# A change to a kernel

A Trainium2 kernel in Tile for eight cores. Each change is traced through the code before it is run; then its result is given, and at the end why.

## The inputs

From the reference program:

~~~python
D_MODEL = 2048
BATCH = 1
SEQ = 256
DEPTH = 2
HEAD_DIM = 128
ROT_DIM = HEAD_DIM // 4
ROPE_THETA = 500000.0
NORM_EPS = 1e-6
DIL_GROUPS = ((128, 1), (512, 4), (2048, 16))
A_SLOTS = D_MODEL // 512
A_HEADS = A_SLOTS * len(DIL_GROUPS)
A_WIDTH = A_SLOTS * HEAD_DIM
B_Q_HEADS = D_MODEL // 256
B_KV_HEADS = B_Q_HEADS // 4
B_HALF_WINDOW = 128
B_WIDTH = B_Q_HEADS * HEAD_DIM
C_HEADS = D_MODEL // 256
C_DK = 128
C_DV = 128
C_WIDTH = C_HEADS * C_DV
C_CHUNK = 64
N_BRANCHES = 3
SPLIT_SIZES = (
    3 * A_HEADS * HEAD_DIM,
    A_WIDTH,
    B_Q_HEADS * HEAD_DIM,
    B_KV_HEADS * HEAD_DIM,
    B_KV_HEADS * HEAD_DIM,
    B_WIDTH,
    C_HEADS * C_DK,
    C_HEADS * C_DK,
    C_HEADS * C_DK,
    C_HEADS * C_DV,
    C_WIDTH,
    N_BRANCHES * D_MODEL,
)
IN_COLS = sum(SPLIT_SIZES)
kernel_name = "hybrid_dilated_window_hgrn2_encoder"
_drawn_inputs = setup_float32
def setup_float32(seed: int = 0) -> dict:
    key = jax.random.key(0)
    ks = jax.random.split(key, 12)
    f32 = jnp.float32
    def dense(k, shape, fan_in):
        return jax.random.normal(k, shape, f32) * (fan_in ** -0.5)
    return {
        "x": jax.random.normal(ks[0], (BATCH, SEQ, D_MODEL), f32),
        "pre_norm": 1.0 + 0.05 * jax.random.normal(ks[1], (DEPTH, D_MODEL), f32),
        "post_norm": 1.0 + 0.05 * jax.random.normal(ks[2], (DEPTH, D_MODEL), f32),
        "w_in": dense(ks[3], (DEPTH, D_MODEL, IN_COLS), D_MODEL),
        "sink_logits": 0.5 * jax.random.normal(ks[4], (DEPTH, B_Q_HEADS), f32),
        "hgrn_lower_bounds": 0.5 * jax.random.normal(ks[5], (DEPTH, C_HEADS * C_DK), f32),
        "hgrn_norm": 1.0 + 0.05 * jax.random.normal(ks[6], (DEPTH, C_WIDTH), f32),
        "w_branch_a": dense(ks[7], (DEPTH, A_WIDTH, D_MODEL), A_WIDTH),
        "w_branch_b": dense(ks[8], (DEPTH, B_WIDTH, D_MODEL), B_WIDTH),
        "w_branch_c": dense(ks[9], (DEPTH, C_WIDTH, D_MODEL), C_WIDTH),
        "w_out": dense(ks[10], (DEPTH, D_MODEL, D_MODEL), D_MODEL),
    }
def setup_float32(seed=0):
    import zlib
    import numpy as np
    out = dict(_drawn_inputs(seed))
    spreads = {}
    factors = {'sink_logits': 8.0}
    for name, (base, spread) in spreads.items():
        noise = np.random.default_rng([zlib.crc32(name.encode()), seed]).standard_normal(out[name].shape)
        drawn = base * np.exp(spread * noise) if base else spread * noise
        out[name] = __import__('jax').numpy.asarray(drawn.astype(out[name].dtype))
    for name, factor in factors.items():
        out[name] = (out[name] * factor).astype(out[name].dtype)
    return out
def setup_inputs():
    return {k: jnp.asarray(v).astype(jnp.bfloat16) for k, v in setup_float32(0).items()}
~~~

## The kernel

This version passes the check below. Parts that the changes do not touch are left out, as marked.

~~~python
from contextlib import ExitStack
import numpy as np
import ml_dtypes
import concourse.bass as bass
from concourse import mybir
BF = mybir.dt.bfloat16
F32 = mybir.dt.float32
ACT = mybir.ActivationFunctionType
OP = mybir.AluOpType
AX = mybir.AxisListType
CORES = ("core_a", "core_b", "hbm")
GROUPS = [list(range(8))]
S = 256
D = 2048
EPS = 1e-6
SCALE = 128 ** -0.5
NEG = -1e30
FLOOR = 3e-5
C_BASE, KV_BASE = 7680, 6144
MERGE = 12800
def input_shard_spec():
    return {
        "x": (None, CORES, None),
        "w_branch_a": (None, None, CORES),
        "w_branch_b": (None, None, CORES),
        "w_branch_c": (None, None, CORES),
        "w_out": (None, CORES, None),
    }
def tables():
    t = np.arange(S)
    inv = 500000.0 ** (-np.arange(0, 32, 2, dtype=np.float32) / 32)
    ang = t[:, None].astype(np.float32) * inv[None, :]
    cos = np.concatenate([np.cos(ang), np.cos(ang)], 1).T
    sin = np.concatenate([-np.sin(ang), np.sin(ang)], 1).T
    n = np.arange(128)
    rope = np.zeros((2, 32, 2, 896), np.float32)
    mask = np.zeros((2, 128, 512), np.float32)
    for e in range(2):
        te = 2 * n + e
        for i, tab in enumerate((cos, sin)):
            rope[e, :, i, 0:640] = np.tile(tab[:, te], (1, 5))
            rope[e, :, i, 640:896] = tab
        mask[e, :, 0:256] = np.where(np.abs(te[:, None] - t[None, :]) <= 64, 0, NEG)
        mask[e, :, 256:384] = np.where((te[:, None] - te[None, :]) % 4 == 0, 0, NEG)
        mask[e, :, 384:512] = np.where((te[:, None] - te[None, :]) % 16 == 0, 0, NEG)
    maskb = np.where(np.abs(t[:, None] - t[None, :]) <= 128, 0, NEG)
    maskb = maskb.reshape(2, 128, 256).transpose(1, 0, 2)
    ident = np.eye(128)
    maskb = maskb.reshape(128, 512)
    p = np.arange(128)
    same = 2.0 * (p[:, None] // 8 == p[None, :] // 8).astype(np.float32)
    i = np.arange(128)
    sel = np.zeros((128, 4, 2, 128), np.uint16)
    s_, t_ = i[:, None], i[None, :]
    d16 = s_ // 16 == t_ // 16
    sel[:, 0] = (d16 & (t_ >= s_))[:, None]
    sel[:, 1] = (~d16 & (t_ > s_))[:, None]
    sel[:, 2] = (d16 & (t_ <= s_))[:, None]
    sel[:, 3] = (~d16 & (t_ < s_))[:, None]
    spans = np.zeros((128, 2, 6, 128), np.float32)
    spans[:, 0, 0] = s_ > t_
    spans[:, 0, 4] = s_ <= t_
    spans[:, 1, 0] = s_ >= t_
    spans[:, 1, 4] = s_ < t_
    for a, L in ((1, 64), (2, 32), (3, 16)):
        pair = s_ // (2 * L) == t_ // (2 * L)
        mid = t_ // (2 * L) * 2 * L + L
        first = t_ < mid
        spans[:, 0, a] = pair & np.where(first, (s_ > t_) & (s_ < mid), (s_ <= t_) & (s_ >= mid))
        spans[:, 1, a] = pair & np.where(first, (s_ >= t_) & (s_ < mid), (s_ < t_) & (s_ >= mid))
    mid = t_ // 16 * 16 + 7
    spans[:, 0, 5] = 1.0 * ((s_ <= t_) & (s_ > mid)) - 1.0 * ((s_ > t_) & (s_ <= mid))
    spans[:, 1, 5] = 1.0 * ((s_ >= t_) & (s_ < mid)) - 1.0 * ((s_ < t_) & (s_ >= mid))
    bf = ml_dtypes.bfloat16
    return (
        rope.astype(bf), mask.astype(bf), ident.astype(bf), maskb.astype(bf), same, sel, spans.astype(bf),
    )
def kernel(tc, ins, outs):
    nc = tc.nc
    pe, dve, act, pool, sp = nc.tensor, nc.vector, nc.scalar, nc.gpsimd, nc.sync
    out = outs[0]
    pid = sp.partition_id()
    hi = sp.snap(pid // 4)
    dhi = dve.snap(dve.partition_id() // 4)
    ahi = act.snap(act.partition_id() // 4)
    phi = pool.snap(pool.partition_id() // 4)
    plo = pe.snap((pe.partition_id() % 2) * 4)
    rope_t, mask_t, ident_t, maskb_t, same_t, sel_t, spans_t = (
        nc.inline_tensor(t, name=f"tab{i}") for i, t in enumerate(tables())
    )
    with ExitStack() as st:
        cp = st.enter_context(tc.sbuf_pool(name="const", bufs=1))
        wp = st.enter_context(tc.sbuf_pool(name="wts", bufs=1))
        hp = st.enter_context(tc.sbuf_pool(name="act", bufs=1))
        pp = st.enter_context(tc.psum_pool(name="psum", bufs=8))
        def ps(tag, shape, dt=F32):
            return pp.tile(shape, dt, tag="ps", name=tag)
        x = cp.tile([128, 2, 256], F32, name="x")
        xb = hp.tile([128, 2, 256], BF, tag="c4", name="xb")
        sp.dma_start(out=xb[:], in_=ins["x"][0].rearrange("(h j) (q f) -> (j q) h f", h=2, q=8))
        neghalf = cp.tile([128, 4], F32, name="neghalf")
        pool.memset(neghalf[:], -0.5)
        same = cp.tile([128, 128], F32, name="same")
        act.dma_start(out=same[:], in_=same_t[:])
        gains = cp.tile([128, 2, 2, 256], BF, name="gains")
        def load_gain(l, i, eng=sp):
            g = ins[("pre_norm", "post_norm")[i]][l : l + 1, :].rearrange("o (q f) -> o q f", q=8)
            eng.dma_start(out=gains[:, l, i, :], in_=g.to_broadcast([16, 8, 256]))
        ident_ = cp.tile([128, 128], BF, name="ident")
        warm = cp.tile([128, 1], F32, name="warm")
        act.activation(warm[:], neghalf[:, 0:1], ACT.Square)
        load_gain(0, 0, act)
        act.dma_start(out=ident_[:], in_=ident_t[:])
        ident = ident_[:]
        maskb = cp.tile([128, 512], BF, name="maskb")
        maska = cp.tile([128, 512], BF, name="maska")
        ropea = cp.tile([32, 2, 896], BF, name="ropea")
        sel = cp.tile([128, 4, 2, 128], mybir.dt.uint16, name="sel")
        spans = cp.tile([128, 2, 6, 128], BF, name="spans")
        lbr = cp.tile([128, 2], BF, name="lbr")
        hgr = cp.tile([128, 2], BF, name="hgr")
        skr = cp.tile([128, 2], BF, name="skr")
        def load_spans():
            sp.dma_start(out=spans[:], in_=spans_t[:])
            sp.dma_start(out=ropea[:], in_=rope_t[bass.ds(hi, 1), :, :, :].rearrange("o p i n -> p (o i) n"))
        def load_masks():
            sp.dma_start(out=sel[:], in_=sel_t[:])
            sp.dma_start(out=maskb[:], in_=maskb_t[:])
            sp.dma_start(out=maska[:], in_=mask_t[bass.ds(hi, 1), :, :].rearrange("o p n -> p (o n)"))
        def load_vectors():
            for l in range(2):
                sp.dma_start(out=lbr[:, l : l + 1], in_=ins["hgrn_lower_bounds"][l, bass.ds(pid * 128, 128)].rearrange("(p o) -> p o", o=1))
                sp.dma_start(out=hgr[:, l : l + 1], in_=ins["hgrn_norm"][l, bass.ds(pid * 128, 128)].rearrange("(p o) -> p o", o=1))
                sp.dma_start(out=skr[:, l : l + 1], in_=ins["sink_logits"][l : l + 1, bass.ds(pid, 1)].to_broadcast([128, 1]))
        z = cp.tile([128, 2, 3, 128], BF, name="z")
        pool.memset(z[:], 0.0)
        coef = cp.tile([128, 2, 2], F32, name="coef")
        sinks = cp.tile([128, 2], F32, name="sinks")
        hgain = cp.tile([128, 2], F32, name="hgain")
        def prep_consts():
            dve.memset(coef[:, 0, :], 0.5)
            d = cp.tile([128, 1], F32, name="lbd")
            dve.tensor_tensor(d[:], lbr[:, 1:2], lbr[:, 0:1], OP.subtract)
            th = cp.tile([128, 1], F32, name="lbt")
            act.activation(th[:], d[:], ACT.Tanh, scale=0.5)
            dve.tensor_scalar(coef[:, 1, 0:1], th[:], -0.25, 0.25, OP.mult, OP.add)
            dve.tensor_scalar(coef[:, 1, 1:2], th[:], 0.25, 0.75, OP.mult, OP.add)
            dve.tensor_copy(sinks[:], skr[:])
            dve.tensor_copy(hgain[:], hgr[:])
        W = [{}, {}]
# ... lines 151 to 157 left out
        for b in range(3):
            col[f"wm{b}"] = sp.snap(pid * 256 + (MERGE + b * D))
        shape = {"w0": (16, 512), "w1": (16, 512), "w2": (16, 512), "wkv": (16, 128)}
        shape.update({f"wm{b}": (16, 256) for b in range(3)})
        shape.update(wa=(4, 256), wb=(8, 256), wc=(8, 256), wo=(2, 2048))
        files = {"wa": "w_branch_a", "wb": "w_branch_b", "wc": "w_branch_c", "wo": "w_out"}
        def load(l, name, step, ks=None, gate=None, ns=None):
            k, n = shape[name]
            if name not in W[l]:
                W[l][name] = wp.tile([128, k, n], BF, tag=name, name=name)
            t = W[l][name]
            lo, hi_ = ks or (0, k)
            na, nb = ns or (0, n)
            if gate is not None:
                dve.tensor_copy(t[0:1, lo:hi_, na : na + 1].rearrange("p k o -> p (k o)"), gate[:, 0 : hi_ - lo])
            v = ins[files[name]][l].rearrange("(k p) n -> p k n", p=128) if name in files else wv[l]
            for i in range(lo, hi_, step):
                c = v[:, i : i + step, :] if name in files else v[:, i : i + step, bass.ds(col[name] + na, nb - na)]
                sp.dma_start(out=t[:, i : i + step, na:nb], in_=c)
        st4 = cp.tile([128, 2, 3, 4], F32, name="st4")
        pool.memset(st4[:], 0.0)
        pool.memset(st4[:, :, 2, 0:2], D * EPS / 8)
        def busy(n):
            t = ps("warm", [128, 256])
            for _ in range(n):
                pe.matmul(t[:], ident, z[:, 0, 0:2, :].rearrange("p a n -> p (a n)"), start=True, stop=True)
        big = hp.tile([128, 4, 8, 256], BF, tag="big", name="big")
        XT = [big[:, 2 * l : 2 * l + 2] for l in range(2)]
        XV = [t.rearrange("p h r (k j) -> p h k r j", k=16) for t in XT]
        XF = [t.rearrange("p h r (k j) -> p k r h j", k=16) for t in XT]
        XK = [t.rearrange("p h r (k j) -> p r h k j", k=16) for t in XT]
        def normed(l, h, r):
            xn = hp.tile([128, 256], BF, tag="xn", bufs=2, name="xn")
            dve.scalar_tensor_tensor(xn[:], x[:, h, :], r, gains[:, l, 0, :], OP.mult, OP.mult)
            return xn
        def send_x(l, h, xn, cc, sem):
            tr = ps("tr", [128, 2, 128], BF)
            for c in range(2):
                pe.transpose(tr[:, c, :], xn[:, c * 128 : (c + 1) * 128], ident)
            send = hp.tile([128, 256], BF, tag="send", bufs=2, name="send")
            sv = send[:].rearrange("p (q c j) -> p c j q", q=8, c=2)
            act.copy(sv, tr[:].rearrange("p c (j q) -> p c j q", q=8))
            inc = cc.remote_dma_broadcast_einops(XT[l][:, h], send[:], remote_sem=cc.sems[sem], repeat="R p f -> S p R f")
            cc.wait_inc(cc.sems[sem], inc, acquire=[XT[l][:, h]])
            return send
        def begin(l):
            w = W[l]
            s_ = [hp.tile([128, 8, 256], BF, tag="s", bufs=2, name=f"s{i}") for i in range(2)]
            pr = {}
            def half_blocks(i, h, ns, ks=range(16)):
                for n in ns:
                    if n % 2 == 0 and 0 in ks:
                        pr[i, h] = ps("proj", [128, 2, 128])
                    for k in ks:
                        pe.matmul(pr[i, h][:, n % 2, :], w[f"w{i}"][:, k, n * 128 : (n + 1) * 128], XV[l][:, h, k], start=k == 0, stop=k == 15)
                    if n % 2 and 15 in ks:
                        half_evac(i, h, n // 2)
            def half_evac(i, h, m):
                sv = s_[i][:].rearrange("p n (s h j) -> p h n s j", h=2, j=16)
                act.copy(sv[:, h, 2 * m : 2 * m + 2], pr[i, h][:].rearrange("p n (s j) -> p n s j", j=16))
                if h == 1:
                    dve.tensor_copy(s_[i][:, 2 * m + 4 : 2 * m + 6, :], s_[i][:, 2 * m : 2 * m + 2, :])
            def chunked(i, hs):
                sv = s_[i][:].rearrange("p n (s h j) -> p h n s j", h=2, j=16)
                t = {(h, n): ps("proj", [128, 128]) for h in hs for n in range(4)}
                for k0 in (0, 8):
                    for h in hs:
                        for k in range(k0, k0 + 8):
                            for n in range(4):
                                pe.matmul(t[h, n][:], w[f"w{i}"][:, k, n * 128 : (n + 1) * 128], XV[l][:, h, k], start=k == 0, stop=k == 15)
                for h in hs:
                    for n in range(4):
                        src = t[h, n][:].rearrange("p (s j) -> p s j", j=16)
                        if n % 2:
                            dve.tensor_copy(sv[:, h, n], src)
                        else:
                            act.copy(sv[:, h, n], src)
                    if h == 1:
                        dve.tensor_copy(s_[i][:, 4:8, :], s_[i][:, 0:4, :])
            def half(i, h):
                half_blocks(i, h, (0, 1, 2, 3))
            def third(m, ns, h=None, ks=range(16)):
                for n in ns:
                    if (m, "r3") not in pr:
                        pr[m, "r3"] = ps("proj", [128, 2, 256])
                    o = (2 * m + n) * 128
                    dst, src = pr[m, "r3"][:, n, :], XF[l]
                    if h is not None:
                        dst, src = dst.rearrange("p (r h j) -> p h r j", h=2, j=16)[:, h], XV[l][:, h]
                    for k in ks:
                        pe.matmul(dst, w["w2"][:, k, o : o + 128], src[:, k], start=k == 0, stop=k == 15)
                return pr[m, "r3"]
            return s_, half_blocks, half, chunked, third
        def layer(l, cc, ev, begun):
# ... lines 252 to 254 left out
            def exchange(i):
                inc = cc.remote_dma_broadcast_einops(
                    r_[i], s_[i][:].rearrange("p s n -> p (s n)"), remote_sem=cc.sems[i], rearrange="R p (S f) -> S p R f"
                )
                cc.wait_inc(cc.sems[i], inc, acquire=[r_[i]])
            pay = hp.tile([128, 640], BF, tag="pay", name="pay")
            def gather(i, lo, hi_):
                src = pay[:, lo:hi_]
                inc = cc.remote_dma_broadcast_einops(ev[i][:], src, remote_sem=cc.sems[4 + i], repeat="R p f -> S p R f")
                cc.wait_inc(cc.sems[4 + i], inc, acquire=[ev[i][:]])
            tm = hp.tile([128, 3, 2, 256], BF, tag="tm", name="tm")
            pm = {}
            def merge(b, h, cs=(0, 1), ks=range(16)):
                if 0 in cs and 0 in ks:
                    pm[b, h] = ps("proj", [128, 2, 128])
                for c in cs:
                    for k in ks:
                        pe.matmul(pm[b, h][:, c, :], w[f"wm{b}"][:, k, c * 128 : (c + 1) * 128], XV[l][:, h, k], start=k == 0, stop=k == 15)
            def merge_gate(b, h):
                act.activation(tm[:, b, :, h * 128 : (h + 1) * 128], pm[b, h][:], ACT.Tanh, scale=0.5)
            def kv_round():
                pk = ps("o", [128, 128])
                xk = XK[l][:, bass.ds(plo, 4), :, :, :].rearrange("p r h k j -> p k r h j")
                for k in range(16):
                    pe.matmul(pk[:], w["wkv"][:, k, :], xk[:, k], start=k == 0, stop=k == 15)
                skv = hp.tile([128, 128], BF, tag="skv", name="skv")
                act.copy(skv[:], pk[:])
                inc = cc.remote_dma_broadcast_einops(RKV[:], skv[:], remote_sem=cc.sems[3], repeat="R p f -> S p R f")
                cc.wait_inc(cc.sems[3], inc, acquire=[RKV[:]])
                return skv
            if l == 0:
                chunked(0, (0, 1))
            else:
                half_round(0, 1)
            exchange(0)
            if l == 0:
                load(l, "w2", 8, gate=s_[0][0:1, 7, 0:16], ns=(0, 256))
                load(l, "wkv", 8)
                load_spans()
                chunked(1, (0,))
            else:
                load(l, "wm0", 8, gate=s_[0][0:1, 7, 0:16])
# ... lines 297 to 299 left out
            c4 = hp.tile([128, 4, 256], BF, tag="c4", name="c4")
            dve.tensor_copy(c4[:], r_[0].rearrange("p (f u) n -> p f u n", u=2)[:, :, bass.ds(dhi, 1), :].rearrange("p f u n -> p f (u n)"))
            f = hp.tile([128, 2, 256], F32, tag="f", name="f")
            act.activation(f[:], c4[:, 1:3, :], ACT.Tanh, scale=0.5)
            thq = hp.tile([128, 256], BF, tag="thq", name="thq")
            act.activation(thq[:], c4[:, 0, :], ACT.Tanh, scale=0.5)
            if l == 1:
                half_blocks(1, 1, (2, 3))
            dve.tensor_scalar(f[:], f[:], coef[:, l, 0:1], coef[:, l, 1:2], OP.mult, OP.add)
            fc = hp.tile([128, 2, 256], F32, tag="fc", name="fc")
            dve.tensor_scalar_max(fc[:], f[:], FLOOR)
            lf = hp.tile([128, 2, 256], BF, tag="lf", name="lf")
# ... lines 312 to 322 left out
            kk = hp.tile([128, 2, 256], BF, tag="kk", name="kk")
            dve.tensor_scalar(kk[:], f[:], -1.0, 1.0, OP.mult, OP.add)
            qc = hp.tile([128, 256], BF, tag="qc", name="qc")
            dve.scalar_tensor_tensor(qc[:], thq[:], 1.0, c4[:, 0, :], OP.add, OP.mult)
            s_.append(hp.tile([128, 8, 256], BF, tag="s", bufs=2, name="s2"))
            pr = {}
            def evac(m):
                act.copy(s_[2][:, 2 * m : 2 * m + 2, :], pr[m][:])
                dve.tensor_copy(s_[2][:, 2 * m + 4 : 2 * m + 6, :], s_[2][:, 2 * m : 2 * m + 2, :])
            if l == 0:
                blocks(0, (0,))
                skv = kv_round()
                load(l, "wm0", 8, gate=skv[0:1, 0:16])
                load_masks()
                load(l, "wm1", 8)
            else:
                blocks(0, (0,), 1)
                blocks(0, (1,), None, range(10))
            trl = ps("tr", [128, 2, 2, 128], BF)
            for d in range(2):
                for c in range(2):
                    pe.transpose(trl[:, d, c, :], lf[:, d, c * 128 : (c + 1) * 128], ident)
            cs = hp.tile([128, 4096], BF, tag="so", name="cs")
            lfT = cs[:, 3584:4096].rearrange("p (d c n) -> p d c n", d=2, c=2)
            dve.tensor_copy(lfT, trl[:])
            pr[0] = blocks(0, (1,), None, range(10 if l else 0, 16))
            el = cs[:, 0:2560].rearrange("p (d a n) -> p d a n", d=2, a=5)
            eqk = cs[:, 2560:3584].rearrange("p (i d n) -> p i d n", i=2, d=2)
            def far_decays(d):
                for c in range(2):
                    e = ps("sc", [128, 4, 128])
                    pe.matmul(e[:].rearrange("p a n -> p (a n)"), lfT[:, d, c, :], spans[:, d, c : c + 4, :].rearrange("p a n -> p (a n)"), start=True, stop=True)
                    act.activation(el[:, d, c : c + 4, c * 128 : (c + 1) * 128], e[:], ACT.Exp)
            def near_decays():
                g = ps("o", [128, 2, 2, 128])
                for d in range(2):
                    for c in range(2):
                        pe.matmul(g[:, d, c, :], lfT[:, d, c, :], spans[:, d, 5, :], start=True, stop=True)
                for i in range(2):
                    act.activation(eqk[:, i], g[:].rearrange("p d c n -> p d (c n)"), ACT.Exp, scale=1.0 - 2.0 * i)
            def decayed(d):
                eng = (dve, pool)[d]
                eng.tensor_tensor(eqk[:, 0, d], eqk[:, 0, d], qc[:], OP.mult)
                eng.tensor_tensor(eqk[:, 1, d], eqk[:, 1, d], kk[:, d, :], OP.mult)
                src = (kk[:, d, :], qc[:]) if d == 0 else (qc[:], kk[:, d, :])
                for c, a in enumerate(src):
                    t = el[:, d, 4 * c, c * 128 : (c + 1) * 128]
                    dve.tensor_tensor(t, t, a[:, c * 128 : (c + 1) * 128], OP.mult)
                for i, L in ((1, 64), (2, 32), (3, 16)):
                    v = lambda t: t.rearrange("p (n u l) -> p u n l", u=2, l=L)
                    for u in range(2):
                        t = v(el[:, d, i, :])[:, u]
                        dve.tensor_tensor(t, t, v(src[u])[:, u], OP.mult)
            def scores(d):
                far = ps("sc", [128, 2, 128])
                near = ps("sc", [128, 2, 128])
                for t in range(2):
                    o = t * 128
                    pe.matmul(near[:, t, :], eqk[:, 1, d, o : o + 128], eqk[:, 0, d, o : o + 128], start=True, stop=True)
                    m = el[:, d, 3, o : o + 128]
                    pe.matmul(far[:, t, :], m, m, start=True, stop=True)
                for i, L in ((2, 32), (1, 64)):
                    for n in range(128 // L):
                        a, b = 2 * L * n, 2 * L * n + L
                        ks, qs = (a, b) if d == 0 else (b, a)
                        dst = far[ks % 128 : ks % 128 + L, a // 128, qs % 128 : qs % 128 + L]
                        pe.matmul(dst, el[:, d, i, ks : ks + L], el[:, d, i, qs : qs + L], start=True, stop=True)
                ends = (el[:, d, 0, 0:128], el[:, d, 4, 128:256])
                end = ps("sc", [128, 128])
                pe.matmul(end[:], ends[d], ends[1 - d], start=True, stop=True)
                return near, far, end
            def select(d, near, far, end):
                dve.copy_predicated(z[:, d, 0:2, :], sel[:, 2 * d], near[:])
                dve.copy_predicated(z[:, d, 0:2, :], sel[:, 2 * d + 1], far[:])
            def swapped(t):
                sw = hp.tile([32, 512], BF, tag="swap", bufs=2, name="swap")
                dve.stream_shuffle(sw[:, 0 : t.shape[-1]], t, [(d + 16) % 32 for d in range(32)])
                return sw
            def rotate(t, cos, sin, u, sw):
                n = t.shape[-1]
                v = lambda a: a.rearrange("p (u n) -> p u n", u=u)
                b = hp.tile([32, 512], BF, tag="rotb", bufs=2, name="rotb")
                pool.tensor_tensor(v(b[:, 0:n]), v(t), cos, OP.mult)
                dve.tensor_tensor(v(sw[:, 0:n]), v(sw[:, 0:n]), sin, OP.mult)
                dve.tensor_tensor(t, sw[:, 0:n], b[:, 0:n], OP.add)
            def half(src, reg=dhi):
                return src.rearrange("p r (n e) -> p r n e", e=2)[:, :, :, bass.ds(reg, 1)].rearrange("p r n e -> p r (n e)")
            def picked(t, n, m, reg):
                return t.rearrange("p (f u) n -> p f u n", u=2)[:, n : n + m, bass.ds(reg, 1), :].rearrange("p f u n -> p f (u n)")
            def operands(t, m):
                v = RKV[:].rearrange("p (q m) n -> p q m n", q=2)[:, bass.ds(phi, 1), m : m + 2, :].rearrange("p q m n -> p (q m) n")
                pool.tensor_copy(t.rearrange("p (m n) -> p m n", m=2), v)
            r2, r3 = r_[1], r_[2]
            rb = hp.tile([128, 512], BF, tag="rb", name="rb")
            vbT = hp.tile([128, 256], BF, tag="vbT", name="vbT")
            ra = hp.tile([128, 896], BF, tag="ra", name="ra")
            far_decays(0)
            near_decays()
            pool.tensor_copy(ra[:, 640:896], r2[:, 3, :])
            dve.tensor_copy(ra[:, 0:384].rearrange("p (r n) -> p r n", r=3), half(r2[:, 0:3, :]))
            dve.tensor_copy(ra[:, 384:640].rearrange("p (r n) -> p r n", r=2), half(r2[:, 4:6, :]))
            pool.tensor_copy(rb[:, 0:256].rearrange("p (o n) -> p o n", o=1), picked(r2, 3, 1, phi))
            operands(rb[:, 256:512], 0)
            nat = [ropea[:, i : i + 1, 640:896].to_broadcast([32, 2, 256]) for i in range(2)]
            parts = [(ra[0:32, o : o + m], ropea[:, 0:1, o : o + m], ropea[:, 1:2, o : o + m], 1) for o, m in ((0, 512), (512, 384))]
            parts.append((rb[0:32, :], nat[0], nat[1], 2))
            sw = [swapped(p[0]) for p in parts[:2]]
            decayed(0)
            blocks(1, (0,))
            evac(0)
            far_decays(1)
            for p, t in zip(parts, sw):
                rotate(*p, t)
            rotate(*parts[2], swapped(parts[2][0]))
            operands(vbT[:], 2)
            z0 = scores(0)
            act.copy(z[:, 0, 2, :], z0[2][:])
            pr[1] = blocks(1, (1,))
            decayed(1)
# ... lines 442 to 444 left out
            if l == 0:
                load(l, "wm2", 8, gate=s_[2][0:1, 7, 0:16])
                load(l, "wb", 8)
                load(l, "wc", 8)
            sb = ps("o", [128, 2, 256])
            for i in range(2):
                pe.matmul(sb[:, i, :], rb[:, i * 128 : (i + 1) * 128], rb[:, 256:512], start=True, stop=True)
            sa = ps("sc", [128, 512])
            for o, n, q, k in ((0, 256, 0, 640), (256, 128, 128, 384), (384, 128, 256, 512)):
                pe.matmul(sa[:, o : o + n], ra[:, q : q + 128], ra[:, k : k + n], start=True, stop=True)
            trv = ps("tr", [128, 2, 2, 128], BF)
            for i in range(2):
                pe.transpose(trv[:, 0, i, :], vbT[:, i * 128 : (i + 1) * 128], ident)
                pe.transpose(trv[:, 1, i, :], c4[:, 3, i * 128 : (i + 1) * 128], ident)
            vbc = hp.tile([128, 2, 2, 128], BF, tag="vbc", name="vbc")
            act.copy(vbc[:], trv[:])
            vb, vc = vbc[:, 0], vbc[:, 1]
            mx = hp.tile([128, 2], F32, tag="mx", name="mx")
            smb = hp.tile([128, 2, 256], F32, tag="f", name="smb")
            for i in range(2):
                dve.tensor_tensor_reduce(
                    smb[:, i, :], sb[:, i, :], maskb[:, i * 256 : i * 256 + 256], SCALE, sinks[:, l : l + 1], OP.add, OP.max, mx[:, i : i + 1]
                )
            nmx = hp.tile([128, 2], F32, tag="nmx", name="nmx")
            dve.tensor_scalar_mul(nmx[:], mx[:], -1.0)
            pbm = hp.tile([128, 2, 256], BF, tag="pbm", name="pbm")
            den = hp.tile([128, 2], F32, tag="den", name="den")
            for i in range(2):
                act.activation(pbm[:, i, :], smb[:, i, :], ACT.Exp, bias=nmx[:, i : i + 1], accum_out=den[:, i : i + 1])
            es = hp.tile([128, 2], F32, tag="es", name="es")
            act.activation(es[:], mx[:], ACT.Exp, bias=sinks[:, l : l + 1], scale=-1.0)
            merge(0, 0, (0,))
            z1 = scores(1)
            merge(0, 0, (1,))
            act.copy(z[:, 1, 2, :], z1[2][:])
            select(1, *z1)
            mxa = hp.tile([128, 1], F32, tag="mxa", name="mxa")
            sma = hp.tile([128, 512], F32, tag="fc", name="sma")
            dve.tensor_tensor_reduce(sma[:], sa[:], maska[:], SCALE, NEG, OP.add, OP.max, mxa[:])
            dve.tensor_scalar_mul(mxa[:], mxa[:], -1.0)
            dve.tensor_tensor(den[:], den[:], es[:], OP.add)
            dve.reciprocal(den[:], den[:])
            for i in range(2):
                dve.tensor_scalar_mul(pbm[:, i, :], pbm[:, i, :], den[:, i : i + 1])
            first8, last8 = range(8), range(8, 16)
            oc = ps("o", [128, 2, 128])
            for t, terms in enumerate((((0, 0, 0), (1, 0, 0), (1, 2, 1)), ((0, 2, 0), (0, 1, 1), (1, 1, 1)))):
                for i, (d, blk, sb_) in enumerate(terms):
                    pe.matmul(oc[:, t, :], z[:, d, blk, :], vc[:, sb_, :], start=i == 0, stop=i == 2)
            ssc = hp.tile([128, 2], F32, tag="ssc", name="ssc")
            junk = hp.tile([128, 256], BF, tag="sq", name="junk")
            for t in range(2):
                act.activation(junk[:, 0:128], oc[:, t, :], ACT.Square, accum_out=ssc[:, t : t + 1])
            msc = hp.tile([128, 2], F32, tag="msc", name="msc")
            dve.tensor_scalar(msc[:], ssc[:], 1.0 / 128, 4 * EPS, OP.mult, OP.add)
            rsc = hp.tile([128, 2], F32, tag="rsc", name="rsc")
            pool.tensor_tensor(rsc[:], msc[:], neghalf[:, 0:2], OP.pow)
            thg = hp.tile([128, 2, 256], BF, tag="thg", name="thg")
            act.activation(thg[:], picked(r3, 2, 2, ahi), ACT.Tanh, scale=0.5)
            va12 = hp.tile([128, 3, 128], BF, tag="va12", name="va12")
# ... lines 505 to 510 left out
            ptb = hp.tile([128, 2, 256], BF, tag="ptb", name="ptb")
            act.copy(ptb[:], trp[:].rearrange("p a b c -> p a (b c)"))
            pa = hp.tile([128, 512], BF, tag="pa", name="pa")
            dna = hp.tile([128, 1], F32, tag="dna", name="dna")
# ... lines 515 to 518 left out
            gbc = hp.tile([128, 2, 256], BF, tag="gbc", name="gbc")
            dve.tensor_tensor(gbc[:], thg[:], picked(r3, 2, 2, dhi), OP.mult)
            on = hp.tile([128, 2, 128], BF, tag="on", name="on")
# ... lines 522 to 537 left out
            va = hp.tile([128, 4, 128], BF, tag="va", name="va")
            act.copy(va[:], trv[:])
            tha = hp.tile([128, 128], BF, tag="tha", name="tha")
# ... lines 541 to 547 left out
            pta = hp.tile([128, 4, 128], BF, tag="pta", name="pta")
            dve.tensor_copy(pta[:], trp[:])
            ga = hp.tile([128, 128], BF, tag="ga", name="ga")
# ... lines 551 to 568 left out
            def rest(b, cs=(0, 1), ks=range(16)):
                merge(b, 1, cs, ks)
                if 1 in cs and 15 in ks:
                    merge_gate(b, 1)
            return tm, rest
        def tail(l, ev, tm, rest, cc, rs, after):
# ... lines 575 to 577 left out
            yT = hp.tile([128, 2, 2, 128], BF, tag="yT", name="yT")
            py = {}
            def products(h, c, bs=(1, 2, 0)):
                cs = slice(c * 128, (c + 1) * 128)
                if 1 in bs:
                    py[h, c] = ps("o", [128, 3, 128])
                for b in bs:
                    wt, n = (("wa", 4), ("wb", 8), ("wc", 8))[b]
                    for i in range(n):
                        src = eva[:, i, h] if b == 0 else evb[:, i, b - 1, h]
                        pe.matmul(py[h, c][:, b, :], w[wt][:, i, cs], src, start=i == 0, stop=i == n - 1)
            yp = {}
            def gated(h, c):
                yp[h, c] = hp.tile([128, 3, 128], F32, tag="yp", bufs=2, name="yp")
                dve.scalar_tensor_tensor(yp[h, c][:], tm[:, :, c, h * 128 : (h + 1) * 128], 1.0, py[h, c][:], OP.add, OP.mult)
            def added(h, c, eng=dve):
                t = yp[h, c]
                eng.tensor_tensor(t[:, 0, :], t[:, 0, :], t[:, 1, :], OP.add)
                eng.tensor_tensor(yT[:, c, h, :], t[:, 0, :], t[:, 2, :], OP.add)
            so = hp.tile([128, 2, 2, 1024], BF, tag="so", name="so")
# ... lines 598 to 669 left out
        def row_sums(l, h, rs, both):
            og = hp.tile([128, 256], F32, tag="og", bufs=2, name="og")
            sq = hp.tile([128, 256], BF, tag="sq", name="sq")
            po = [ps("tr", [128, 128]) for u in range(2)]
            for u in range(2):
                fs = slice(u * 128, (u + 1) * 128)
                for r in range(8):
                    pe.matmul(po[u][:], ident, rs[:, h, u, r, :], start=r == 0, stop=r == 7)
                act.activation(sq[:, fs], po[u][:], ACT.Square, accum_out=st4[:, h, u, 0:1])
                dve.tensor_tensor(og[:, fs], po[u][:], gains[:, l, 1, fs], OP.mult)
                if both:
                    sq3 = hp.tile([128, 128], BF, tag="sq3", bufs=2, name="sq3")
                    dve.scalar_tensor_tensor(sq3[:], x[:, h, fs], 2.0, og[:, fs], OP.mult, OP.mult, accum_out=st4[:, h, u, 2:3])
            if both:
                for u in range(2):
                    fs = slice(u * 128, (u + 1) * 128)
                    act.activation(sq[:, fs], og[:, fs], ACT.Square, accum_out=st4[:, h, u, 3:4])
            return og
        def joined(h, lo, hi_):
            n = hi_ - lo
            tot = ps("sc", [128, 3, 4])
            pe.matmul(tot[:, :, 0:n], same[:], st4[:, h, :, lo:hi_], start=True, stop=True)
            ts = hp.tile([128, 4], F32, tag="ts", bufs=4, name="ts")
            dve.tensor_reduce(ts[:, 0:n], tot[:, :, 0:n].rearrange("p u n -> p n u"), AX.X, OP.add)
            return ts
        def post_scale(h):
            ts = joined(h, 0, 1)
            r = hp.tile([128, 1], F32, tag="rs", bufs=4, name="rs")
            pool.tensor_tensor(r[:], ts[:, 0:1], neghalf[:, 0:1], OP.pow)
            return r
        def next_stats(h):
            return joined(h, 1, 4)
        def next_scale(r, ts):
            t2 = hp.tile([128, 2], F32, tag="t2", bufs=2, name="t2")
            dve.scalar_tensor_tensor(t2[:, 0:1], ts[:, 2:3], r[:], ts[:, 1:2], OP.mult, OP.add)
            dve.scalar_tensor_tensor(t2[:, 1:2], t2[:, 0:1], r[:], ts[:, 0:1], OP.mult, OP.add)
            r2 = hp.tile([128, 1], F32, tag="rs", bufs=4, name="rs")
            pool.tensor_tensor(r2[:], t2[:, 1:2], neghalf[:, 0:1], OP.pow)
            return r2[:]
        def residual(h, og, r):
            dve.scalar_tensor_tensor(x[:, h, :], og[:], r[:], x[:, h, :], OP.mult, OP.add)
        RCV = hp.tile([128, 8, 256], BF, tag="r2", name="r2")
        RKV = hp.tile([128, 8, 128], BF, tag="rkv", name="rkv")
        ev = [hp.tile([128, 8, n], BF, tag=f"ev{n}", name=f"ev{n}") for n in (128, 512)]
# ... lines 714 to 716 left out
        load(0, "w0", 4, (0, 8))
        sq = hp.tile([128, 256], BF, tag="sq", name="sq")
        dve.tensor_copy(x[:], xb[:])
        for h in range(2):
            act.activation(sq[:], xb[:, h, :], ACT.Square, accum_out=st4[:, h, 0, 1:2])
            if h == 0:
                act.mul(gains[:, 0, 0, :], gains[:, 0, 0, :], 64.0)
        xn = []
        for h in range(2):
            tot = ps("sc", [128, 3])
            pe.matmul(tot[:], same[:], st4[:, h, :, 1], start=True, stop=True)
            ts = hp.tile([128, 4], F32, tag="ts", bufs=4, name="ts")
            dve.tensor_reduce(ts[:, 0:1], tot[:], AX.X, OP.add)
            r0 = hp.tile([128, 1], F32, tag="rs", bufs=4, name="rs")
            pool.tensor_tensor(r0[:], ts[:, 0:1], neghalf[:, 0:1], OP.pow)
            xn.append(r0)
        busy(2)
        xn = [normed(0, h, xn[h][:]) for h in range(2)]
        for h in range(2):
            snd = send_x(0, h, xn[h], cc, h)
        busy(10)
        act.activation(warm[:], neghalf[:, bass.ds(ahi, 1)], ACT.Square)
        first_gather.__exit__(None, None, None)
        load(0, "w0", 4, (8, 16), snd[0:1, 0:16])
        load_vectors()
# ... lines 742 to 744 left out
        for l in range(2):
# ... lines 746 to 748 left out
            rs = hp.tile([128, 2, 2, 8, 128], BF, tag="rsd", name="rsd")
# ... lines 750 to 772 left out
            else:
                ov = out[0].rearrange("(r h j) (q f) -> h (j q) r f", h=2, j=16, q=8)
                with tc.collective(replica_groups=GROUPS, shared_outs=[rs[:], XT[0]], sems=7) as cc:
# ... lines 776 to 778 left out
                    def finish(h, us):
                        xo = hp.tile([128, 256], BF, tag="xn", bufs=2, name="xo")
                        dve.scalar_tensor_tensor(xo[:], ogs[h][:], rr[h][:], x[:, h, :], OP.mult, OP.add)
                        for pr_, sem in us:
                            inc = cc.remote_dma_broadcast_einops(XT[0][pr_, h], xo[pr_, :], remote_sem=cc.sems[sem], repeat="R p f -> S p R f")
                            cc.wait_inc(cc.sems[sem], inc, acquire=[XT[0][pr_, h]])
                    def after(i):
# ... lines 786 to 791 left out
                        else:
                            t = XT[0][0:1, 0, 7, 0:1]
                            dve.tensor_copy(t, t)
                            sp.dma_start(out=ov[0], in_=XT[0][:, 0])
                            busy(12)
                            ogs[1] = row_sums(1, 1, rs, False)
                            rr[1] = post_scale(1)
                            us = [(slice(0, 64), 5), (slice(64, 128), 6)]
                            finish(1, us)
                            for pr_, _ in us:
                                sp.dma_start(out=ov[1][pr_], in_=XT[0][pr_, 1])
                    tail(1, ev, tm, rest, cc, rs, after)
~~~

## The check

Each version is built for the chip and then run in the instruction-level simulator with its race detector on. The run must end, and the outputs must be finite and agree with the reference within bounds. A version can fail by a data race, a semaphore race, a deadlock, NaN or inf, wrong values, a read of memory that it has not written, or a refusal by the build. The simulator fills memory that was never written with NaN and refuses most reads of bytes that still belong to an earlier tile. Tile gives a tile its slot at its first write; tiles of one tag take their slots in the order in which the code first writes them, while other ready work may be reordered; a deadlock over slots is found when the kernel is built.

## Change 1, to the kernel above

~~~diff
--- before.py
+++ after.py
@@ -34,29 +34,29 @@
     sin = np.concatenate([-np.sin(ang), np.sin(ang)], 1).T
     n = np.arange(128)
     rope = np.zeros((2, 32, 2, 896), np.float32)
-    mask = np.zeros((2, 128, 512), np.float32)
+    mask = np.zeros((2, 128, 1024), np.float32)
     for e in range(2):
         te = 2 * n + e
         for i, tab in enumerate((cos, sin)):
             rope[e, :, i, 0:640] = np.tile(tab[:, te], (1, 5))
             rope[e, :, i, 640:896] = tab
-        mask[e, :, 0:256] = np.where(np.abs(te[:, None] - t[None, :]) <= 64, 0, NEG)
-        mask[e, :, 256:384] = np.where((te[:, None] - te[None, :]) % 4 == 0, 0, NEG)
-        mask[e, :, 384:512] = np.where((te[:, None] - te[None, :]) % 16 == 0, 0, NEG)
-    maskb = np.where(np.abs(t[:, None] - t[None, :]) <= 128, 0, NEG)
+        mask[e, :, 0:256] = np.where(np.abs(te[:, None] - t[None, :]) > 64, 1, 0)
+        mask[e, :, 256:384] = np.where((te[:, None] - te[None, :]) % 4 != 0, 1, 0)
+        mask[e, :, 384:512] = np.where((te[:, None] - te[None, :]) % 16 != 0, 1, 0)
+    maskb = np.where(np.abs(t[:, None] - t[None, :]) > 128, 1, 0)
     maskb = maskb.reshape(2, 128, 256).transpose(1, 0, 2)
     ident = np.eye(128)
-    maskb = maskb.reshape(128, 512)
+    mask[:, :, 512:] = maskb.reshape(128, 512)
     p = np.arange(128)
     same = 2.0 * (p[:, None] // 8 == p[None, :] // 8).astype(np.float32)
     i = np.arange(128)
-    sel = np.zeros((128, 4, 2, 128), np.uint16)
+    sel = np.zeros((128, 4, 128), np.uint16)
     s_, t_ = i[:, None], i[None, :]
     d16 = s_ // 16 == t_ // 16
-    sel[:, 0] = (d16 & (t_ >= s_))[:, None]
-    sel[:, 1] = (~d16 & (t_ > s_))[:, None]
-    sel[:, 2] = (d16 & (t_ <= s_))[:, None]
-    sel[:, 3] = (~d16 & (t_ < s_))[:, None]
+    sel[:, 0] = d16 & (t_ >= s_)
+    sel[:, 1] = ~d16 & (t_ > s_)
+    sel[:, 2] = d16 & (t_ <= s_)
+    sel[:, 3] = ~d16 & (t_ < s_)
     spans = np.zeros((128, 2, 6, 128), np.float32)
     spans[:, 0, 0] = s_ > t_
     spans[:, 0, 4] = s_ <= t_
@@ -73,7 +73,7 @@
     spans[:, 1, 5] = 1.0 * ((s_ >= t_) & (s_ < mid)) - 1.0 * ((s_ < t_) & (s_ >= mid))
     bf = ml_dtypes.bfloat16
     return (
-        rope.astype(bf), mask.astype(bf), ident.astype(bf), maskb.astype(bf), same, sel, spans.astype(bf),
+        rope.astype(bf), mask.astype(np.int8), ident.astype(bf), same, sel, spans.astype(np.int8),
     )
 def kernel(tc, ins, outs):
     nc = tc.nc
@@ -85,7 +85,7 @@
     ahi = act.snap(act.partition_id() // 4)
     phi = pool.snap(pool.partition_id() // 4)
     plo = pe.snap((pe.partition_id() % 2) * 4)
-    rope_t, mask_t, ident_t, maskb_t, same_t, sel_t, spans_t = (
+    rope_t, mask_t, ident_t, same_t, sel_t, spans_t = (
         nc.inline_tensor(t, name=f"tab{i}") for i, t in enumerate(tables())
     )
     with ExitStack() as st:
@@ -100,33 +100,39 @@
         sp.dma_start(out=xb[:], in_=ins["x"][0].rearrange("(h j) (q f) -> (j q) h f", h=2, q=8))
         neghalf = cp.tile([128, 4], F32, name="neghalf")
         pool.memset(neghalf[:], -0.5)
+        ident_ = cp.tile([128, 128], BF, name="ident")
+        pool.dma_start(out=ident_[:], in_=ident_t[:])
+        ident = ident_[:]
+        st4 = cp.tile([128, 2, 3, 4], F32, name="st4")
+        pool.memset(st4[:], 0.0)
+        pool.memset(st4[:, :, 2, 0:2], D * EPS / 8)
         same = cp.tile([128, 128], F32, name="same")
         act.dma_start(out=same[:], in_=same_t[:])
         gains = cp.tile([128, 2, 2, 256], BF, name="gains")
         def load_gain(l, i, eng=sp):
             g = ins[("pre_norm", "post_norm")[i]][l : l + 1, :].rearrange("o (q f) -> o q f", q=8)
             eng.dma_start(out=gains[:, l, i, :], in_=g.to_broadcast([16, 8, 256]))
-        ident_ = cp.tile([128, 128], BF, name="ident")
         warm = cp.tile([128, 1], F32, name="warm")
         act.activation(warm[:], neghalf[:, 0:1], ACT.Square)
         load_gain(0, 0, act)
-        act.dma_start(out=ident_[:], in_=ident_t[:])
-        ident = ident_[:]
-        maskb = cp.tile([128, 512], BF, name="maskb")
-        maska = cp.tile([128, 512], BF, name="maska")
+        masks = cp.tile([128, 1024], BF, name="masks")
+        maska, maskb = masks[:, 0:512], masks[:, 512:1024]
         ropea = cp.tile([32, 2, 896], BF, name="ropea")
-        sel = cp.tile([128, 4, 2, 128], mybir.dt.uint16, name="sel")
+        sel = cp.tile([128, 4, 128], mybir.dt.uint16, name="sel")
         spans = cp.tile([128, 2, 6, 128], BF, name="spans")
         lbr = cp.tile([128, 2], BF, name="lbr")
         hgr = cp.tile([128, 2], BF, name="hgr")
         skr = cp.tile([128, 2], BF, name="skr")
         def load_spans():
-            sp.dma_start(out=spans[:], in_=spans_t[:])
+            s8 = hp.tile([128, 1536], mybir.dt.int8, tag="ev512", name="s8")
+            sp.dma_start(out=s8[:], in_=spans_t[:].rearrange("p d a n -> p (d a n)"))
+            pool.tensor_copy(spans[:].rearrange("p d a n -> p (d a n)"), s8[:])
+            m8 = hp.tile([128, 1024], mybir.dt.int8, tag="rsd", name="m8")
+            sp.dma_start(out=m8[:], in_=mask_t[bass.ds(hi, 1), :, :].rearrange("o p n -> p (o n)"))
+            pool.tensor_scalar_mul(masks[:], m8[:], NEG)
             sp.dma_start(out=ropea[:], in_=rope_t[bass.ds(hi, 1), :, :, :].rearrange("o p i n -> p (o i) n"))
-        def load_masks():
+        def load_selects():
             sp.dma_start(out=sel[:], in_=sel_t[:])
-            sp.dma_start(out=maskb[:], in_=maskb_t[:])
-            sp.dma_start(out=maska[:], in_=mask_t[bass.ds(hi, 1), :, :].rearrange("o p n -> p (o n)"))
         def load_vectors():
             for l in range(2):
                 sp.dma_start(out=lbr[:, l : l + 1], in_=ins["hgrn_lower_bounds"][l, bass.ds(pid * 128, 128)].rearrange("(p o) -> p o", o=1))
@@ -174,13 +180,10 @@
             for i in range(lo, hi_, step):
                 c = v[:, i : i + step, :] if name in files else v[:, i : i + step, bass.ds(col[name] + na, nb - na)]
                 sp.dma_start(out=t[:, i : i + step, na:nb], in_=c)
-        st4 = cp.tile([128, 2, 3, 4], F32, name="st4")
-        pool.memset(st4[:], 0.0)
-        pool.memset(st4[:, :, 2, 0:2], D * EPS / 8)
         def busy(n):
-            t = ps("warm", [128, 256])
+            t = ps("warm", [128, 128])
             for _ in range(n):
-                pe.matmul(t[:], ident, z[:, 0, 0:2, :].rearrange("p a n -> p (a n)"), start=True, stop=True)
+                pe.matmul(t[:], ident, ident, start=True, stop=True)
         big = hp.tile([128, 4, 8, 256], BF, tag="big", name="big")
         XT = [big[:, 2 * l : 2 * l + 2] for l in range(2)]
         XV = [t.rearrange("p h r (k j) -> p h k r j", k=16) for t in XT]
@@ -289,8 +292,8 @@
             exchange(0)
             if l == 0:
                 load(l, "w2", 8, gate=s_[0][0:1, 7, 0:16], ns=(0, 256))
+                load_spans()
                 load(l, "wkv", 8)
-                load_spans()
                 chunked(1, (0,))
             else:
                 load(l, "wm0", 8, gate=s_[0][0:1, 7, 0:16])
@@ -333,7 +336,7 @@
                 blocks(0, (0,))
                 skv = kv_round()
                 load(l, "wm0", 8, gate=skv[0:1, 0:16])
-                load_masks()
+                load_selects()
                 load(l, "wm1", 8)
             else:
                 blocks(0, (0,), 1)
@@ -392,17 +395,21 @@
                 pe.matmul(end[:], ends[d], ends[1 - d], start=True, stop=True)
                 return near, far, end
             def select(d, near, far, end):
-                dve.copy_predicated(z[:, d, 0:2, :], sel[:, 2 * d], near[:])
-                dve.copy_predicated(z[:, d, 0:2, :], sel[:, 2 * d + 1], far[:])
+                dve.copy_predicated(z[:, d, 0:2, :], sel[:, 2 * d : 2 * d + 1, :].to_broadcast([128, 2, 128]), near[:])
+                dve.copy_predicated(z[:, d, 0:2, :], sel[:, 2 * d + 1 : 2 * d + 2, :].to_broadcast([128, 2, 128]), far[:])
             def swapped(t):
                 sw = hp.tile([32, 512], BF, tag="swap", bufs=2, name="swap")
                 dve.stream_shuffle(sw[:, 0 : t.shape[-1]], t, [(d + 16) % 32 for d in range(32)])
                 return sw
-            def rotate(t, cos, sin, u, sw):
+            def cosines(t, cos, sin, u):
                 n = t.shape[-1]
                 v = lambda a: a.rearrange("p (u n) -> p u n", u=u)
                 b = hp.tile([32, 512], BF, tag="rotb", bufs=2, name="rotb")
                 pool.tensor_tensor(v(b[:, 0:n]), v(t), cos, OP.mult)
+                return b
+            def rotate(t, cos, sin, u, sw, b):
+                n = t.shape[-1]
+                v = lambda a: a.rearrange("p (u n) -> p u n", u=u)
                 dve.tensor_tensor(v(sw[:, 0:n]), v(sw[:, 0:n]), sin, OP.mult)
                 dve.tensor_tensor(t, sw[:, 0:n], b[:, 0:n], OP.add)
             def half(src, reg=dhi):
@@ -421,19 +428,21 @@
             pool.tensor_copy(ra[:, 640:896], r2[:, 3, :])
             dve.tensor_copy(ra[:, 0:384].rearrange("p (r n) -> p r n", r=3), half(r2[:, 0:3, :]))
             dve.tensor_copy(ra[:, 384:640].rearrange("p (r n) -> p r n", r=2), half(r2[:, 4:6, :]))
-            pool.tensor_copy(rb[:, 0:256].rearrange("p (o n) -> p o n", o=1), picked(r2, 3, 1, phi))
-            operands(rb[:, 256:512], 0)
             nat = [ropea[:, i : i + 1, 640:896].to_broadcast([32, 2, 256]) for i in range(2)]
             parts = [(ra[0:32, o : o + m], ropea[:, 0:1, o : o + m], ropea[:, 1:2, o : o + m], 1) for o, m in ((0, 512), (512, 384))]
             parts.append((rb[0:32, :], nat[0], nat[1], 2))
+            cb = [cosines(*p) for p in parts[:2]]
+            pool.tensor_copy(rb[:, 0:256].rearrange("p (o n) -> p o n", o=1), picked(r2, 3, 1, phi))
+            operands(rb[:, 256:512], 0)
             sw = [swapped(p[0]) for p in parts[:2]]
+            for p, t, b in zip(parts, sw, cb):
+                rotate(*p, t, b)
+            cb = cosines(*parts[2])
             decayed(0)
             blocks(1, (0,))
             evac(0)
             far_decays(1)
-            for p, t in zip(parts, sw):
-                rotate(*p, t)
-            rotate(*parts[2], swapped(parts[2][0]))
+            rotate(*parts[2], swapped(parts[2][0]), cb)
             operands(vbT[:], 2)
             z0 = scores(0)
             act.copy(z[:, 0, 2, :], z0[2][:])
@@ -467,20 +476,20 @@
                 )
             nmx = hp.tile([128, 2], F32, tag="nmx", name="nmx")
             dve.tensor_scalar_mul(nmx[:], mx[:], -1.0)
+            merge(0, 0, (0,))
+            z1 = scores(1)
+            merge(0, 0, (1,))
+            act.copy(z[:, 1, 2, :], z1[2][:])
             pbm = hp.tile([128, 2, 256], BF, tag="pbm", name="pbm")
             den = hp.tile([128, 2], F32, tag="den", name="den")
             for i in range(2):
                 act.activation(pbm[:, i, :], smb[:, i, :], ACT.Exp, bias=nmx[:, i : i + 1], accum_out=den[:, i : i + 1])
             es = hp.tile([128, 2], F32, tag="es", name="es")
             act.activation(es[:], mx[:], ACT.Exp, bias=sinks[:, l : l + 1], scale=-1.0)
-            merge(0, 0, (0,))
-            z1 = scores(1)
-            merge(0, 0, (1,))
-            act.copy(z[:, 1, 2, :], z1[2][:])
             select(1, *z1)
             mxa = hp.tile([128, 1], F32, tag="mxa", name="mxa")
             sma = hp.tile([128, 512], F32, tag="fc", name="sma")
-            dve.tensor_tensor_reduce(sma[:], sa[:], maska[:], SCALE, NEG, OP.add, OP.max, mxa[:])
+            dve.tensor_tensor_reduce(sma[:], sa[:], maska, SCALE, NEG, OP.add, OP.max, mxa[:])
             dve.tensor_scalar_mul(mxa[:], mxa[:], -1.0)
             dve.tensor_tensor(den[:], den[:], es[:], OP.add)
             dve.reciprocal(den[:], den[:])
@@ -717,10 +726,9 @@
         load(0, "w0", 4, (0, 8))
         sq = hp.tile([128, 256], BF, tag="sq", name="sq")
         dve.tensor_copy(x[:], xb[:])
+        dve.tensor_scalar_mul(gains[:, 0, 0, :], gains[:, 0, 0, :], 64.0)
         for h in range(2):
             act.activation(sq[:], xb[:, h, :], ACT.Square, accum_out=st4[:, h, 0, 1:2])
-            if h == 0:
-                act.mul(gains[:, 0, 0, :], gains[:, 0, 0, :], 64.0)
         xn = []
         for h in range(2):
             tot = ps("sc", [128, 3])
@@ -730,11 +738,11 @@
             r0 = hp.tile([128, 1], F32, tag="rs", bufs=4, name="rs")
             pool.tensor_tensor(r0[:], ts[:, 0:1], neghalf[:, 0:1], OP.pow)
             xn.append(r0)
-        busy(2)
+        busy(4)
         xn = [normed(0, h, xn[h][:]) for h in range(2)]
         for h in range(2):
             snd = send_x(0, h, xn[h], cc, h)
-        busy(10)
+        busy(20)
         act.activation(warm[:], neghalf[:, bass.ds(ahi, 1)], ACT.Square)
         first_gather.__exit__(None, None, None)
         load(0, "w0", 4, (8, 16), snd[0:1, 0:16])
@@ -793,7 +801,7 @@
                             t = XT[0][0:1, 0, 7, 0:1]
                             dve.tensor_copy(t, t)
                             sp.dma_start(out=ov[0], in_=XT[0][:, 0])
-                            busy(12)
+                            busy(24)
                             ogs[1] = row_sums(1, 1, rs, False)
                             rr[1] = post_scale(1)
                             us = [(slice(0, 64), 5), (slice(64, 128), 6)]
~~~

### Trace

1. Hunks in order.
 - `tables()`: the mask becomes 0/1, shape (2,128,1024), with the old `maskb` in columns 512:1024; `sel` shrinks to (128,4,128); mask and spans ship as int8; the separate `maskb` table goes.
 - Head: `ident_` is loaded by `pool.dma_start`; `st4` and its memsets move up; `masks` is one bf16 [128,1024] tile with two slices.
 - `load_spans` stages through `s8` (tag "ev512") and `m8` (tag "rsd"), then converts on Pool. `load_masks` becomes `load_selects`.
 - `busy` multiplies ident by ident into [128,128].
 - `load_spans` moves ahead of the "wkv" load.
 - `select` broadcasts `sel`.
 - `rotate` is split into `cosines` and `rotate`, and reordered.
 - `merge(0,0)`, `scores(1)` and one `act.copy` move above the two Exp calls.
 - The gains scale moves to DVE; busy counts double.

2. Does int8 lose any value? The spans entries are differences of products with 0 or 1. In row 5, `(s_ <= t_) & (s_ > mid)` and `(s_ > t_) & (s_ <= mid)` exclude each other, so the entries are -1, 0 and 1. The mask is 0 or 1, inverted to mark forbidden positions: `> 64`, `% 4 != 0`, `% 16 != 0`, `> 128`. All are exact in int8 and in bf16.

3. `pool.tensor_scalar_mul(masks[:], m8[:], NEG)`: 1 × -1e30 gives the same bf16 value as the old table, and 0 × -1e30 gives -0.0, which adds as zero. The Trainium skill's GPSIMD page has ordinary elementwise work computed in fp32, so -1e30 is not forced into an integer. Both operands lie in SBUF, which Pool may reach. No infinity is made: the old sums already held -1e30.

4. Shapes. `maskb.reshape(2,128,256).transpose(1,0,2)` then `.reshape(128,512)` fills `mask[:, :, 512:]`, broadcast over e. On chip, `maskb[:, i*256 : i*256+256]` slices an AP at columns 512+256i: i=0 reads 512:768, i=1 reads 768:1024. `maska` covers 0:512, and the call passes `maska` without `[:]`. `s8` is [128,1536] = 2·6·128, matching the rearranged `spans_t`. `m8` is [128,1024], matching one e of `mask_t`. The unpacking has six names for six returned tables, in the same order: rope, mask, ident, same, sel, spans. DMA source and destination are both int8, so no cast is asked of the SP queue.

5. Who writes spans and masks before their first read? `load_spans()` runs at l==0 only, straight after `exchange(0)` and the w2 load. `far_decays(0)` reads spans much later in the code, `sb`'s reduction reads `maskb` and `sa`'s reads `maska`, all after the Pool conversions, so Tile attaches RAW waits. Layer 1 reuses the constants. `ropea` is still loaded there.

6. Can the staging tiles take the slots? Tag "rsd" has bufs=1 and 8192 bytes for `rs`; `m8` needs 1024. `rs` is made in the layer loop and received in the tail, after `m8`'s only reader, so the order is m8, rs(0), rs(1), and m8 ends with a local Pool op. Tag "ev512" also has one 8192-byte slot. The printed write of `ev[1]` is `remote_dma_broadcast_einops(ev[i][:], src, ...)` inside `gather`, after `pay` is filled. The printed write of `s8` is the DMA in `load_spans`, much earlier. By first writes the order is s8 then ev[1], and s8 is released after `pool.tensor_copy(spans...)`, which waits on one local load. No cycle in those lines.

7. Could a peer write `ev[1]` while this core still reads `s8`? And would opening the layer's collective with ev among its outputs claim the slot before `s8`, leaving `s8` waiting on a tile that lives into layer 1? The lines that open that collective (746 to 748) are left out, and the Trainium skill does not say when a collective claims its outputs. This stays an unresolved risk, a deadlock if it is real; it is not shown by a printed line.

8. Pool queue. The new Pool copies wait on SP loads, which stand behind the gated w2 load. That gate reads `s_[0]`, filled by local matmuls and copies. Nothing in that chain needs a later Pool instruction, so Pool stalls and resumes. The Pool `ident` load is a plain SWDGE copy, legal, and precedes every reader of `ident`.

9. `busy`: ident is bf16 [128,128] for both operands, the output is fp32 [128,128], 512 bytes of one bank, never read. `z` is still zeroed by `pool.memset(z[:], 0.0)`, so the unselected entries hold zeros.

10. `select`: `sel[:, 2*d : 2*d+1, :].to_broadcast([128,2,128])` gives rows 0 and 1 for d=0, and 2 and 3 for d=1. The old table repeated the same data over its axis of 2, so the predicate is equal. It is a zero-step free dimension on a read; three dimensions fit.

11. Rotation. Tag "rotb", bufs=2: cb[0] and cb[1] take the slots. The third `cosines` needs cb[0] back; its last reader is `rotate(*parts[0], ...)`, now issued before it. "swap" runs likewise: two tiles, both read by the two rotates, then the third `swapped`. Does a cosine read rotated data? Parts 0 and 1 cover ra[0:512] and ra[512:896], disjoint; `cosines` and `swapped` read them before the in-place `dve.tensor_tensor(t, ...)`. All of ra is written by the three copies above. For rb, both halves are written by Pool before `cosines(*parts[2])`, and `swapped(parts[2][0])` is evaluated before the rotate that writes rb. The u=2 views are [32,2,256] on both sides. The values are unchanged.

12. Moved block. No PSUM tile lies among the Exp and `es` lines, so the first-write order of tag "ps" stays pm, near, far, end. ACT's `act.copy(z[:, 1, 2, :], z1[2][:])` now stands before the Exps and waits for PE. PE needs slots freed by readers that stand earlier in the code, such as `select(0, *z0)` on DVE. It does not need the Exps, which read `smb` in SBUF. `pbm` and `den` are consumed only after the moved lines. The ring closes nowhere.

13. Gains. `dve.tensor_scalar_mul(gains[:, 0, 0, :], ..., 64.0)` comes after `load_gain(0, 0, act)` and before `normed`, which reads it; scaling by a power of two is exact in bf16. The `st4` memsets now come earlier but still precede every `accum_out` into it. The new const sizes do not grow: masks 2048 bytes equals the two old ones, and sel falls from 2048 to 1024 bytes.

14. Weighing: no fault follows from the printed lines. The riskiest new access is `s8` in the "ev512" slot, closed as far as printed by `pool.tensor_copy(spans..., s8[:])`, its only reader, long before `gather` first writes `ev[1]`. If the hidden collective claims ev at its opening, a slot deadlock at build would be met first. The forecast is a pass, with that reservation.

Verdict before the run: it passes the check (chance of passing: 64 in 100).

### Result

The version deadlocked.

~~~text
concourse.bass_interp.DeadlockException: Deadlock detected!
Tile s8_399 (needed by I-400, InstDMACopy from kernel.py::128) is waiting for a slot of tag 'ev512' of pool 'act' (bufs=1); all of that tag's slots are held by ev512_148.
If the tiles on a line above must be live at the same time, raise bufs= for their tag or give some of them another tag.
Core 0, ins I-401, InstTensorCopy from kernel.py::129 deadlocked waiting for instruction I-400, InstDMACopy from kernel.py::128 to complete in instruction I-401
Core 0, ins I-403, InstDMACopy from kernel.py::131 deadlocked waiting for instruction I-400, InstDMACopy from kernel.py::128 to start in instruction I-403
Core 0, ins I-404, InstTensorScalarPtr from kernel.py::132 deadlocked waiting for instruction I-403, InstDMACopy from kernel.py::131 to complete in instruction I-404
Core 0, ins I-404, InstTensorScalarPtr from kernel.py::132 deadlocked waiting for instruction I-401, InstTensorCopy from kernel.py::129 to start in instruction I-404
Core 0, ins I-405, InstDMACopy from kernel.py::133 deadlocked waiting for instruction I-403, InstDMACopy from kernel.py::131 to start in instruction I-405
Core 0, ins I-407, InstDMACopy from kernel.py::182 deadlocked waiting for instruction I-405, InstDMACopy from kernel.py::133 to start in instruction I-407
Core 0, ins I-408, InstDMACopy from kernel.py::182 deadlocked waiting for instruction I-407, InstDMACopy from kernel.py::182 to start in instruction I-408
Core 0, ins I-562, InstRemoteDMABroadcastHostgenTriggerAnt from kernel.py::259 deadlocked waiting for instruction I-404, InstTensorScalarPtr from kernel.py::132 to start in instruction I-562
Core 0, ins I-563, InstRemoteWaitInc from kernel.py::262 deadlocked waiting for instruction I-562, InstRemoteDMABroadcastHostgenTriggerAnt from kernel.py::259 to complete in instruction I-563
Core 0, ins I-565, InstDMACopy from kernel.py::182 dea
~~~

## Trying a fix

Step 7 named this risk: I-400, line 128, wants an 'ev512' slot for s8_399, but ev512_148, likely claimed when a collective opened, holds bufs=1 into layer 1. Staging needs a slot whose next owner comes later: 'so', where cs follows. m8 stays in 'rsd'; rs is likely first written later.

~~~diff
--- before.py
+++ after.py
@@ -125,5 +125,5 @@
         skr = cp.tile([128, 2], BF, name="skr")
         def load_spans():
-            s8 = hp.tile([128, 1536], mybir.dt.int8, tag="ev512", name="s8")
+            s8 = hp.tile([128, 1536], mybir.dt.int8, tag="so", name="s8")
             sp.dma_start(out=s8[:], in_=spans_t[:].rearrange("p d a n -> p (d a n)"))
             pool.tensor_copy(spans[:].rearrange("p d a n -> p (d a n)"), s8[:])
~~~

The 1536 bytes fit the 8192 that cs already takes under 'so', so space does not grow. The first write of cs waits for the Pool copy into spans, which far_decays needs anyway, and that copy needs nothing from cs. The remaining risk is the second staging tile: m8 in 'rsd' could show a like deadlock if a left-out line claims rs early. A pass is the more likely outcome. Chance of passing: 82 in 100.

The patched version passed the check.

The run confirms that moving `s8` to the 'so' slot clears the deadlock, and that `m8` can stay in 'rsd'; the patched version was not run on a chip. When `ev512_148` took its slot, and when `rs` is first written, remain guesses at left-out lines. The patch cures the fault for the check and keeps the int8 staging. It gives up some freedom: `dve.tensor_copy(lfT, trl[:])`, the first write of `cs`, now waits in layer 0 for the Pool copy into `spans`.

## Why change 1 failed

The check gives a slot at a tile's first write, and with `bufs=1` a second tile of the tag waits until the first is released. `ev` is built once before the layer loop, and `tail(1, ev, tm, rest, cc, rs, after)` still takes it in layer 1. The message says that `ev512_148` held the only slot when `s8_399` needed it. The wait cannot end: the Pool copies of `load_spans` wait for the loads, and I-562, the remote broadcast of a later `exchange`, waits for I-404, the second of those copies, to start. The work that would let `ev` go comes after that exchange. Before the change, `load_spans` loaded `spans` straight into its own constant tile, so no load there waited for a slot of a shared tag.

On a chip. The build stops while the instructions are being ordered, so no program exists and nothing reaches a chip.

The trace in hindsight. Step 6 went wrong: "By first writes the order is s8 then ev[1]". It took `remote_dma_broadcast_einops(ev[i][:], src, ...)` in `gather` as the tile's first write and did not ask when a buffer that peers write takes its bytes. Step 7 asked exactly that, named a deadlock, and then set it aside as "not shown by a printed line".

Printed lines pointed to the risk. `layer(l, cc, ev, begun)` receives an already open `cc`, and the tail's collective lists buffers that peers write at its opening, in `shared_outs=[rs[:], XT[0]]`. That the layer's collective does the same with `ev` is likely, but its opening is left out.

Step 8 fell with it: its chain for Pool counted the loads and the w2 gate, and left out the slot that the load of `s8` waits for. The release of that slot needs an exchange that stands behind the Pool copies, so Pool stalls and does not resume. Step 14 repeats the error of step 6 when it counts the access closed because `gather` first writes `ev[1]` long after the Pool copy. The `rsd` part of step 6 stands, since the patched version keeps `m8` there and passes. Step 7's other question, a peer writing over `s8`, has no place in the patched version, where `s8` no longer shares a slot with `ev[1]`.

To carry over. When a short-lived staging tile borrows the tag of a longer-lived tile, check when that tile takes its slot and when its last use frees it, across all layers. For a buffer that peers write, do not look only at where the first send is written. With `bufs=1`, a staging tile first written inside that span waits for its end, and the build deadlocks if that end needs work that waits for the staging tile.
